# A change to a kernel

A Trainium2 kernel in raw Bass. Each change is traced through the code before it is run; then its result is given, and at the end why.

## The inputs

From the reference program:

~~~python
D_MODEL = 1024
BATCH = 1
SEQ = 1024
DEPTH = 1
DSA_HEADS = D_MODEL // 128
DSA_HEAD_DIM = 64
DSA_LATENT = D_MODEL // 8
IDX_HEADS = 4
IDX_DIM = 32
TOPK_MAX = 256
DIFF_HEADS = D_MODEL // 256
DIFF_QK_DIM = 64
DIFF_V_DIM = 2 * DIFF_QK_DIM
DSA_OUT = DSA_HEADS * DSA_HEAD_DIM
DIFF_OUT = DIFF_HEADS * DIFF_V_DIM
MIX_WIDTH = DSA_OUT + DIFF_OUT
IN_SPLITS = (DSA_HEADS * DSA_HEAD_DIM,
             DSA_LATENT,
             IDX_HEADS * IDX_DIM,
             IDX_DIM,
             IDX_HEADS,
             DIFF_HEADS * 2 * DIFF_QK_DIM,
             DIFF_HEADS * 2 * DIFF_QK_DIM,
             DIFF_HEADS * DIFF_V_DIM)
IN_WIDTH = sum(IN_SPLITS)
Q_BLOCK = 128
N_GROUPS = 4
EXPERTS_PER_GROUP = 8
N_EXPERTS = N_GROUPS * EXPERTS_PER_GROUP
EXPERT_TOPK = 2
D_EXPERT = D_MODEL // 4
EPS = 1e-6
kernel_name = "hybrid_dsa_diffattn_hmoe_block"
_drawn_inputs = setup_inputs
def setup_inputs(seed: int = 0) -> dict:
    key = jax.random.key(seed)
    ks = jax.random.split(key, 26)
    f32 = jnp.float32
    D = D_MODEL
    def nrm(k, shape, std):
        return jax.random.normal(k, shape, f32) * std
    def gain(k, shape):
        return 1.0 + 0.05 * jax.random.normal(k, shape, f32)
    return {
        "x": nrm(ks[0], (BATCH, SEQ, D), 1.0),
        "c": nrm(ks[1], (BATCH, D), 1.0),
        "w_ada": nrm(ks[2], (DEPTH, D, 6 * D), 0.5 * D ** -0.5),
        "b_ada": nrm(ks[3], (DEPTH, 6 * D), 0.02),
        "g_attn": gain(ks[4], (DEPTH, D)),
        "w_in": nrm(ks[5], (DEPTH, D, IN_WIDTH), D ** -0.5),
        "g_kv": gain(ks[6], (DEPTH, DSA_LATENT)),
        "w_uk": nrm(ks[7], (DEPTH, DSA_HEADS, DSA_LATENT, DSA_HEAD_DIM), DSA_LATENT ** -0.5),
        "w_uv": nrm(ks[8], (DEPTH, DSA_HEADS, DSA_LATENT, DSA_HEAD_DIM), DSA_LATENT ** -0.5),
        "lam_q1": nrm(ks[9], (DEPTH, DIFF_QK_DIM), 0.1),
        "lam_k1": nrm(ks[10], (DEPTH, DIFF_QK_DIM), 0.1),
        "lam_q2": nrm(ks[11], (DEPTH, DIFF_QK_DIM), 0.1),
        "lam_k2": nrm(ks[12], (DEPTH, DIFF_QK_DIM), 0.1),
        "g_sub": gain(ks[13], (DEPTH, DIFF_V_DIM)),
        "w_out": nrm(ks[14], (DEPTH, MIX_WIDTH, D), MIX_WIDTH ** -0.5),
        "g_moe": gain(ks[15], (DEPTH, D)),
        "w_group": nrm(ks[16], (DEPTH, D, N_GROUPS), D ** -0.5),
        "b_group": nrm(ks[17], (DEPTH, N_GROUPS), 0.01),
        "w_router": nrm(ks[18], (DEPTH, D, N_EXPERTS), D ** -0.5),
        "b_router": nrm(ks[19], (DEPTH, N_EXPERTS), 0.01),
        "w_gate": nrm(ks[20], (DEPTH, N_EXPERTS, D, D_EXPERT), D ** -0.5),
        "w_up": nrm(ks[21], (DEPTH, N_EXPERTS, D, D_EXPERT), D ** -0.5),
        "w_down": nrm(ks[22], (DEPTH, N_EXPERTS, D_EXPERT, D), D_EXPERT ** -0.5),
        "g_final": gain(ks[23], (D,)),
    }
def setup_inputs(seed=0):
    import zlib
    import numpy as np
    out = dict(_drawn_inputs(seed))
    spreads = {}
    factors = {'g_kv': 7.386,
     'lam_q1': 8.0,
     'lam_k1': 8.0,
     'lam_k2': 43.744,
     'g_sub': 5.134,
     'g_moe': 3.457,
     'b_group': 8.0,
     'b_router': 8.0,
     'lam_q2': 8.0}
    for name, (base, spread) in spreads.items():
        noise = np.random.default_rng([zlib.crc32(name.encode()), seed]).standard_normal(out[name].shape)
        drawn = base * np.exp(spread * noise) if base else spread * noise
        out[name] = __import__('jax').numpy.asarray(drawn.astype(out[name].dtype))
    for name, factor in factors.items():
        out[name] = (out[name] * factor).astype(out[name].dtype)
    return out
~~~

## The kernel

This version passes the check below. Parts that the changes do not touch are left out, as marked.

~~~python
import math
from contextlib import ExitStack
import concourse.bass as bass
from concourse import mybir
F32 = mybir.dt.float32
I32 = mybir.dt.int32
U32 = mybir.dt.uint32
ALU = mybir.AluOpType
ACT = mybir.ActivationFunctionType
AX_X = mybir.AxisListType.X
P = 128
BANK = 512
def tile_at(i):
    return ("diff", "dsa")[i // 32], i // 8 % 4, 7 - i % 8
def groups_of(i):
# ... lines 16 to 21 stand in the diff
                 g_sub, w_out, g_moe, w_group, b_group, w_router, b_router, w_gate, w_up, w_down, g_final, out):
    _, S, D = x.shape
    T = S // P
    KC = D // P
    _, NH, LAT, DH = w_uk.shape
    DV = g_sub.shape[1]
    QD = lam_q1.shape[1]
# ... lines 29 to 33 left out
    IH = 4
    ID = 32
    OFF_LAT = NH * DH
    OFF_FQ = OFF_LAT + LAT + IH * ID + ID + IH
    NIDX = OFF_FQ - OFF_LAT
    DIFF = (w_in.shape[2] - OFF_FQ) // 3
    NDIFF = DIFF // DV
    TOPK = min(256, S // 4)
# ... lines 42 to 46 left out
    FIXED = 4
    WIDE = 10
    PAIRS = (NE - FIXED - WIDE) // 2
    EXTRA = 3
    RING = 5
    NOV = 21
    BODY = FIXED + WIDE + PAIRS
    NSTEP = BODY + EXTRA
# ... lines 55 to 66 stand in the diff
    while len(order) < BODY:
        order += [a for a in (next(wide, None), next(paired, None)) if a is not None]
    order += list(range(BODY, NSTEP))
    first_w, at = [], 0
    for tile in order:
        first_w.append(at)
        at += 2 if FIXED + WIDE <= tile < BODY else 1
    first_w.append(at)
    assert NSTEP % 2 == 0 and (NOV - EXTRA) % 2 == 0
    assert NH == 2 * UNITS and NDIFF == UNITS and DE == 256 and NE == 32 and NG == 4 and T0 == 2
    sel_tiles = list(range(T0, T))
    sc_off, at = {}, 0
    for t in sel_tiles:
        sc_off[t] = at
# ... lines 81 to 86 stand in the diff
    ctx = ExitStack()
    with ctx:
        def sb(name, shape, dt=F32):
            return ctx.enter_context(nc.sbuf_tensor(name, shape, dt))
        def sem(name):
            return ctx.enter_context(nc.semaphore(name))
        class Chain:
            def __init__(self, eng, s):
                self.eng, self.s, self.base, self.n = eng, s, 0, 0
            def __call__(self, ins):
                ins.then_inc(self.s, 1)
                self.n += 1
                self.eng.wait_ge(self.s, self.base + self.n)
            def loop(self, u, per):
                self.start = self.n if isinstance(self.base, int) and self.base == 0 else self.start
                self.base, self.n, self.per = self.start + u * per, 0, per
            def leave(self, times, late=0):
                assert self.n == self.per - late, (self.n, self.per, late)
                self.n, self.base = self.start + times * self.per - late, 0
        HT = sb("HT", [P, KC, S])
        QKV = sb("QKV", [P, 6 * 4096])
        X = sb("X", [P, 8192])
        SC = sb("SC", [P, SCW])
        BIAS = sb("BIAS", [P, 3, S])
        R = sb("R", [P, S])
        ident = sb("ident", [P, P])
        ones = sb("ones", [P, P])
        before = sb("before", [P, P])
# ... lines 115 to 124 left out
        gkv = sb("gkv", [P, LAT])
        gsub = sb("gsub", [P, DV])
        lam2 = sb("lam2", [P, 4])
        wuk = sb("wuk", [P, NH, DH])
        wuv = sb("wuv", [P, NH, DH])
        wgr = sb("wgr", [P, KC, NR])
# ... lines 131 to 136 stand in the diff
        rin = sb("rin", [P, 4, 2])
        osb = sb("osb", [P, 2, P])
        osq = sb("osq", [P, P])
# ... lines 140 to 146 left out
        eid = sb("eid", [P, NE], I32)
        tie = sb("tie", [P, NE])
        ovi = sb("ovi", [P, NOV + 2], I32)
        PS = ctx.enter_context(nc.psum_tensor("PS", [P, 8, BANK], F32))
        vrows = BIAS[0:MODC + 2 * KC, 0, 0:P]
        lamv = BIAS[:, 1, 0:4 * QD].rearrange("p (a n) -> p a n", a=4)
# ... lines 153 to 163 stand in the diff
        WS = X[:, 5 * S:7 * S].rearrange("p (a j n) -> p a j n", a=2, j=KC)
        zero_rows = X[:, 7 * S:8 * S]
        k_at = {"dsa": 0, "diff": 4 * 4096}
        q_at = {"dsa": 2 * 4096, "diff": 3 * 4096}
        vd = QKV[:, 4096:2 * 4096].rearrange("p (t n) -> p t n", t=T)
        vf = QKV[:, 5 * 4096:6 * 4096]
        HF = HT[:, :, :].rearrange("p k n -> p (k n)")
        sc_buf = [X[:, 2 * S * n:2 * S * (n + 1)].rearrange("p (m n) -> p m n", m=2) for n in range(3)]
        PT = X[:, 6 * S:8 * S].rearrange("p (g n) -> p g n", g=4)
        wo = QKV[:, 3 * 4096:5 * 4096].rearrange("p (k n) -> p k n", k=KC)
        mod_rows = QKV[:, 5 * 4096:6 * 4096]
# ... lines 175 to 190 left out
        sel_tmp = [[BIAS[:, i, :] for i in range(3)], [X[:, S * i:S * (i + 1)] for i in (2, 3, 4)]]
        def dist(t):
            return R[:, S - P * (t + 1):S]
        consts, pchain = sem("consts"), sem("pchain")
        small_in = sem("small_in")
        x_in = [sem(f"x_in{i}") for i in range(T // 2)]
# ... lines 197 to 205 stand in the diff
        cols_ps, cols_sb, cexp_done, cact_done = sem("cols_ps"), sem("cols_sb"), sem("cexp_done"), sem("cact_done")
        sq_done, rstd_done, xn_done = sem("sq_done"), sem("rstd_done"), sem("xn_done")
        xt_ps, xt_act, xt_dve, aff_done = sem("xt_ps"), sem("xt_act"), sem("xt_dve"), sem("aff_done")
        wcopy = sem("wcopy")
        iqk_ps, iqk_sb, lat_ps, lat_sb, lat_sq, lat_rstd, ckv_done = (
            sem(n) for n in ("iqk_ps", "iqk_sb", "lat_ps", "lat_sb", "lat_sq", "lat_rstd", "ckv_done"))
        ckvT_ps, ckvT_sb = sem("ckvT_ps"), sem("ckvT_sb")
        ix_ps, ix_relu, ix_acc, ix_mask = sem("ix_ps"), sem("ix_relu"), sem("ix_acc"), sem("ix_mask")
        kv_ps, kv_sb, pj_ps, pj_sb = sem("kv_ps"), sem("kv_sb"), sem("pj_ps"), sem("pj_sb")
        dchain, sel_done = sem("dchain"), sem("sel_done")
        qk_done, bias_diff, bias_dsa, max_done, exp_done, probs_done = (
            sem(n) for n in ("qk_done", "bias_diff", "bias_dsa", "max_done", "exp_done", "probs_done"))
        tr_done, pt_act, pt_dve, pv_done = (sem(n) for n in ("tr_done", "pt_act", "pt_dve", "pv_done"))
        o_square, o_rstd, o_done, ot_done, ot_copied, half_copied = (
            sem(n) for n in ("o_square", "o_rstd", "o_done", "ot_done", "ot_copied", "half_copied"))
        wo_in, gf_in = sem("wo_in"), sem("gf_in")
        op_ps, x2_done, x2_sq, x2_rstd, h2_done = (
            sem(n) for n in ("op_ps", "x2_done", "x2_sq", "x2_rstd", "h2_done"))
        h2_out = [sem(f"h2_out{i}") for i in range(2)]
        h2T_ps, h2T_sb, lg_ps, lg_sb = (sem(n) for n in ("h2T_ps", "h2T_sb", "lg_ps", "lg_sb"))
        gexp_done, gmax_done, e2_in, e2_done, sel_ps, sel_in = (
            sem(n) for n in ("gexp_done", "gmax_done", "e2_in", "e2_done", "sel_ps", "sel_in"))
        oh_done, lst_ps, route_done = sem("oh_done"), sem("lst_ps"), sem("route_done")
        gu_in = [sem(f"gu_in{i}") for i in range(RING)]
        dn_in = [sem(f"dn_in{i}") for i in range(RING)]
        xg_in = [sem(f"xg_in{i}") for i in range(2)]
        y_out = [sem(f"y_out{i}") for i in range(2)]
        idx_done, t_ps, t_sb, gu_ps, sg_done, hid_done, ht_ps, ht_sb, dn_ps, y_sb, rows_out = (
            sem(n) for n in ("idx_done", "t_ps", "t_sb", "gu_ps", "sg_done", "hid_done", "ht_ps",
                             "ht_sb", "dn_ps", "y_sb", "rows_out"))
        yg_in = [sem(f"yg_in{i}") for i in range(4)]
        cb_done, fin_sq, fin_rstd, fin_done, fin_out = (
            sem(n) for n in ("cb_done", "fin_sq", "fin_rstd", "fin_done", "fin_out"))
# ... lines 239 to 247 left out
        hh_done, x2_half = sem("hh_done"), sem("x2_half")
# ... lines 249 to 267 left out
        def gate_up_load(sp, e, b):
            for dst, src in ((gu_at[b][:, 0:2048], wg_d), (gu_at[b][:, 2048:4096], wu_d)):
                sp.dma_start(dst, src[bass.ds(e, 1)].rearrange("o p n -> (o p) n")).then_inc(gu_in[b], 16)
        def down_load(sp, e, b):
            sp.dma_start(dn_at[b], wd_d[bass.ds(e, 1)].rearrange("o p n -> (o p) n")).then_inc(dn_in[b], 16)
        eid_done = sem("eid_done")
        passed, zero_done, fill_out = sem("passed"), sem("zero_done"), sem("fill_out")
        def settle(eng):
            eng.sem_inc(passed, 1)
        block = ctx.enter_context(nc.Block())
        @block.sync
        def _(sp):
            sp.dma_start(vrows[0:MODC, :], b_ada[0, 0:2 * D].rearrange("(j p) -> j p", p=P)).then_inc(vec_in, 16)
            for i, v in enumerate((c, g_attn)):
# ... lines 282 to 290 left out
            def b_load(r):
                sp.dma_start(brow[:, r % 2, :], b_ada[:, BANK * (4 + r):BANK * (5 + r)]).then_inc(b_in[r % 2], 16)
            for i in range(4):
                ada_load(i)
            for r in range(2):
                b_load(r)
            for i in range(4):
# ... lines 298 to 309 stand in the diff
                    ada_load(8 + r)
            for i in range(2, 4):
# ... lines 312 to 319 stand in the diff
                    sp.dma_start(WS[:, b], win_d[:, :, bass.ds(a * (2 * P) + (OFF_FQ + P * (b - 4)), P)]
                                 ).then_inc(ws_in[b], 16)
                    sp.dma_start(y_dram[bass.ds(a * (2 * P) + (BODY + NOV - 16 + b) * P, P), :], zero_rows
# ... lines 323 to 330 stand in the diff
            sp.wait_ge(pv_done, GROUPS[NA])
            for t in range(T):
                sp.dma_start(XT[:, t, :], x_d[t]).then_inc(x_in[min(t, 1)], 16)
                if t == 0:
                    sp.dma_start(mod_rows[:, D:4 * D], mod_dram[:, D:4 * D].partition_broadcast(P).rearrange(
# ... lines 336 to 349 left out
            def store(n, row, b):
                sp.wait_ge(y_sb, n + 1)
                sp.dma_start(y_dram[bass.ds(row, P), :], ysb[b]).then_inc(y_out[b], 16)
            def expert_of(w):
                step = max(n for n in range(NSTEP) if first_w[n] <= w)
                tile, half = order[step], w - first_w[step]
# ... lines 356 to 388 left out
            with sp.Fori(0, (NOV - EXTRA) // 2) as i:
                for b in range(2):
                    with sp.If(n_ov > 2 * i + (b + EXTRA)):
# ... lines 392 to 395 left out
                        sp.wait_ge(y_out[b], i * 16 + 16 * (NSTEP // 2 + 1))
                        settle(sp)
            for b in range(2):
                sp.wait_ge(y_out[b], 16 * (NSTEP // 2))
# ... lines 400 to 405 left out
        def _(pool):
            link = Chain(pool, pchain)
            pool.memset(ident[:, :], 0.0).then_inc(pchain, 1)
# ... lines 409 to 413 left out
            pool.memset(ones[:, :], 1.0).then_inc(consts, 1)
# ... lines 415 to 425 left out
            pool.affine_select(out=R[:, :], in_=R[:, :], compare_op=ALU.is_ge, fill=NEG, base=S - P,
                               pattern=[[-1, S]], channel_multiplier=1).then_inc(consts, 1)
# ... lines 428 to 431 left out
            rstd(0, T, D).then_inc(rstd_done, 1)
            pool.wait_ge(wi_in, 16)
            for k in range(4):
                pool.tensor_copy(WIK[:, :, ID * k:ID * (k + 1)], WI[:, :, LAT + IH * ID:LAT + IH * ID + ID]
                                 ).then_inc(wcopy, 1)
# ... lines 437 to 444 stand in the diff
                for j in range(KC):
                    pool.tensor_scalar(w[:, j, :], w[:, j, :], cact[:, j:j + 1], 0.0, ALU.mult, ALU.add
                                       ).then_inc(pchain, 1)
                link.n += KC
                pool.wait_ge(pchain, link.n)
                for n in (4, 2):
                    link(pool.tensor_tensor(w[:, 0:n, :], w[:, 0:n, :], w[:, n:2 * n, :], ALU.add))
                pool.tensor_tensor(w[:, 0, :], w[:, 0, :], w[:, 1, :], ALU.add).then_inc(acc_pool, 1)
            for r in (4, 5):
                chunk_sums(r)
# ... lines 455 to 468 stand in the diff
            def dsa_bias(j):
                i, m = NA // 2 + j // 2, j % 2
                _, u, t = tile_at(i)
                w = P * (t + 1)
                src = SC[:, sc_off[t]:sc_off[t] + w] if t >= T0 else dist(t)
                pool.wait_ge(max_done, NA + j - 2 if j >= 2 else 2 * T * (UNITS - 1))
# ... lines 475 to 482 left out
            for i, t in enumerate(sel_tiles):
                w = P * (t + 1)
                sc = SC[:, sc_off[t]:sc_off[t] + w]
                above, _, run = (a[:, 0:w] for a in sel_tmp[i % 2])
                pool.wait_ge(sel_kept, i + 1)
# ... lines 488 to 490 left out
            pool.wait_ge(sel_done, NS)
# ... lines 492 to 554 left out
            for t in range(T):
                pool.wait_ge(fin_sq, t + 1)
                rstd(3 * T + t, 1, D).then_inc(fin_rstd, 1)
# ... lines 558 to 560 left out
        def _(act):
# ... lines 562 to 571 left out
            act.activation(cexp[:, :], cols[:, MODC:MODC + KC], ACT.Exp, scale=-1.0).then_inc(cexp_done, 1)
            for t in range(T):
# ... lines 574 to 576 left out
                act.activation(BIAS[:, 2, :], XT[:, t, :], ACT.Square, accum_out=ss[:, t:t + 1]).then_inc(sq_done, 1)
            act.dma_start(wuk[:, :, :], w_uk[0].rearrange("h c d -> c h d")).then_inc(small_in, 16)
            act.dma_start(wuv[:, :, :], w_uv[0].rearrange("h c d -> c h d")).then_inc(small_in, 16)
# ... lines 580 to 582 left out
            for g in range(0, 2 * KC, 2):
                act.wait_ge(xt_ps, g + 1)
                act.activation(HT[:, g // 2, 0:BANK], PS[:, g % 4, :], ACT.Identity, bias=mod[:, g // 2:g // 2 + 1],
# ... lines 586 to 601 stand in the diff
                    act.wait_ge(lat_sq, t)
                act.activation(BIAS[:, 2, 0:LAT], X[:, 2 * S + LAT * t:2 * S + LAT * (t + 1)], ACT.Square,
                               accum_out=ss[:, T + t:T + t + 1]).then_inc(lat_sq, 1)
            for n in range(IH * NS):
                t = sel_tiles[n // IH]
                act.wait_ge(ix_ps, n + 1)
# ... lines 608 to 636 stand in the diff
                act.activation(sc, sc, ACT.Exp, bias=nmx[:, i % 4, m:m + 1], scale=-1.0,
                               accum_out=rs[:, i % 4, m:m + 1]).then_inc(exp_done, 1)
            def keep_turned(i, j):
# ... lines 640 to 644 left out
                act.activation(PT[:, g % 4, 0:w], PS[:, 4 + g % 2, 0:w], ACT.Copy).then_inc(pt_act, 1)
# ... lines 646 to 653 left out
            def copy_out(i):
                _, u, t = tile_at(i)
                act.wait_ge(ot_done, i + 1)
                act.activation(HT[:, UNITS + u, P * t:P * (t + 1)], PS[:, 6 + i % 2, 256:384], ACT.Copy
                               ).then_inc(ot_copied, 1)
            def copy_half(h):
                act.wait_ge(pv_done, GROUPS[NA // 2 + 4 * h + 4])
                act.activation(HT[:, h // 2, BANK * (1 - h % 2):BANK * (2 - h % 2)], PS[:, 6 + h % 2, :], ACT.Copy
                               ).then_inc(half_copied, 1)
# ... lines 663 to 669 stand in the diff
                    if not on_dve(GROUPS[i] + j):
                        keep_turned(i, j)
                if 2 <= i < NA // 2 + 2:
                    copy_out(i - 2)
                elif i > NA // 2 and i % 4 == 0:
# ... lines 675 to 745 left out
        def _(dve):
# ... lines 747 to 757 left out
            def ada_sums(b, count):
                w = ada[b]
# ... lines 760 to 762 left out
                                                  in1=w[:, 0, :], op0=ALU.mult, op1=ALU.add))
                dve.sem_inc(count, 1)
# ... lines 765 to 773 stand in the diff
                dve.wait_ge(ada_in[i], 16)
                ada_sums(i, acc_cols)
# ... lines 776 to 780 left out
            for g in range(1, 2 * KC, 2):
                dve.wait_ge(xt_ps, g + 1)
# ... lines 783 to 797 left out
            for t in range(T):
                dve.wait_ge(lat_ps, t + 1)
                dve.tensor_copy(ckv[:, LAT * t:LAT * (t + 1)], PS[:, 4 + t % 2, 0:LAT]).then_inc(lat_sb, 1)
                dve.tensor_scalar(iw[:, t, :], PS[:, 4 + t % 2, LAT:LAT + IH], IH ** -0.5, None, ALU.mult
                                  ).then_inc(lat_sb, 1)
            dve.wait_ge(lat_sb, 2 * T)
            for n in range(IH * NS):
                t, h = sel_tiles[n // IH], n % IH
                w = P * (t + 1)
                dst = SC[:, sc_off[t]:sc_off[t] + w]
                dve.wait_ge(ix_relu, n + 1)
                if h == 0:
                    dve.tensor_scalar(dst, RL[:, n % 2, 0:w], iw[:, t, h:h + 1], None, ALU.mult).then_inc(ix_acc, 1)
                else:
# ... lines 812 to 819 stand in the diff
                                         scalar=ss[:, T + t:T + t + 1], in1=gkv[:, :], op0=ALU.mult, op1=ALU.mult
                                         ).then_inc(ckv_done, 1)
# ... lines 822 to 855 stand in the diff
                sc = SC[:, sc_off[t]:sc_off[t] + w]
                above, on, run = (a[:, 0:w] for a in sel_tmp[i % 2])
                th = thr.bitcast(F32)[:, i:i + 1]
                if i >= 2:
                    dve.wait_ge(sel_done, i - 1)
                dve.tensor_scalar(above, sc, th, 0.0, ALU.is_gt, ALU.add, accum_out=cnt[:, 1, i:i + 1]
                                  ).then_inc(dchain, 1)
                link.n += 1
                link(dve.tensor_scalar(on, sc, th, None, ALU.is_equal))
                dve.tensor_scalar(cnt[:, 1, i:i + 1], cnt[:, 1, i:i + 1], -1.0, float(TOPK), ALU.mult, ALU.add
                                  ).then_inc(dchain, 1)
                link.n += 1
                link(dve.tensor_tensor_scan(run, dist(t), on, 0.0, ALU.max, ALU.add))
                dve.scalar_tensor_tensor(out=run, in0=run, scalar=cnt[:, 1, i:i + 1], in1=on, op0=ALU.is_le,
                                         op1=ALU.mult).then_inc(sel_kept, 1)
            def score(i, m):
# ... lines 872 to 879 left out
                c0 = S - w if i < NA // 2 else 0
# ... lines 881 to 884 left out
            def normalize(i):
# ... lines 886 to 893 left out
                dve.tensor_scalar(rin[:, r, 1:2], rin[:, r, 1:2], lam2[:, 0:1], None, ALU.mult).then_inc(dchain, 1)
# ... lines 895 to 905 left out
            def sub_norm(i):
# ... lines 907 to 910 left out
                dve.scalar_tensor_tensor(out=osb[:, b, :], in0=PS[:, 6 + b, 0:DV], scalar=oss[:, 2 + b:3 + b],
                                         in1=gsub[:, :], op0=ALU.mult, op1=ALU.mult).then_inc(o_done, 1)
            dve.wait_ge(sel_done, NS)
            for i in range(2):
# ... lines 915 to 921 stand in the diff
                    if on_dve(GROUPS[i] + j):
                        keep_turned(i, j)
# ... lines 924 to 937 left out
            for t in range(T + 2):
# ... lines 939 to 950 left out
                if t < T:
                    for h in range(2):
                        n = 2 * t + h
                        part = slice(BANK * h, BANK * (h + 1))
# ... lines 955 to 978 left out
            em, tmp, carry, ri, past = rbig[0], rbig[1], rbig[5], rbig[6], rbig[7]
# ... lines 980 to 1009 left out
            n_ov, ov_end, ov_base, key_e, place, cap, base, jump = (ovc[:, i, :] for i in range(8))
# ... lines 1011 to 1146 left out
        def _(pe):
# ... lines 1148 to 1150 left out
            pe.transpose(PS[:, 6, 0:nv], vrows, ident[0:nv, 0:nv]).then_inc(cols_ps, 1)
            pe.wait_ge(xn_done, T)
            for g in range(2 * KC):
                j, half = g // 2, g % 2
                if g >= 4:
                    pe.wait_ge(xt_act if half == 0 else xt_dve, (g - 4) // 2 + 1)
# ... lines 1157 to 1159 left out
                end.then_inc(xt_ps, 1)
# ... lines 1161 to 1170 left out
            for n in range(4):
                for j in range(KC):
                    end = pe.matmul(PS[:, n, :], WI[:, j, LAT:LAT + P] if n < 2 else WIK[:, j, :],
                                     HT[:, j, BANK * (n % 2):BANK * (n % 2 + 1)], start=(j == 0), stop=(j == KC - 1))
                end.then_inc(iqk_ps, 1)
            def ada_row(r):
                if r >= 4:
                    pe.wait_ge(acc_pool, r - 3)
                else:
# ... lines 1180 to 1187 stand in the diff
            for r in range(4):
                ada_row(r)
            for t in range(T):
                if t >= 2:
                    pe.wait_ge(lat_sb, 2 * (t - 1))
                for j in range(KC):
# ... lines 1194 to 1228 stand in the diff
                                     start=(j == 0), stop=(j == KC - 1))
                end.then_inc(pj_ps, 1)
            def project_rows(b, half):
                for i in range(4):
                    t = 4 * half + i
                    for j in range(KC):
# ... lines 1235 to 1254 stand in the diff
                kind, u, t = tile_at(i)
                w, n = P * (t + 1), score_bank(i)
                if i >= 1:
                    pe.wait_ge(max_done, score_banks_free(i))
                for c0 in range(0, w, BANK):
                    c1 = min(c0 + BANK, w)
# ... lines 1261 to 1272 left out
            def turn(i, j):
# ... lines 1274 to 1277 left out
                for m in range(1 if i < NA // 2 else 2):
                    for b in range(b0, b1):
                        c0 = P * (b - b0 + m * (b1 - b0))
# ... lines 1281 to 1283 left out
            def pv(i, j):
# ... lines 1285 to 1295 left out
                for b in range(b0, b1):
# ... lines 1297 to 1300 left out
                    for m in range(2):
                        c0, v0 = P * (b - b0 + m * (b1 - b0)), DH * (2 * u + m)
# ... lines 1303 to 1449 left out
~~~

## The check

Each version is built for the chip and then run in the instruction-level simulator with its race detector on. The run must end, and the outputs must be finite and agree with the reference within bounds. A version can fail by a data race, a semaphore race, a deadlock, NaN or inf, wrong values, a read of memory that it has not written, or a refusal by the build. The simulator fills memory that was never written with NaN and refuses most reads of bytes that still belong to an earlier tile.

## Change 1, to the kernel above

~~~diff
--- before.py
+++ after.py
@@ -16,6 +16,8 @@
     kind, _, t = tile_at(i)
     step = 4 if kind == "diff" else 2
     return [(b, min(b + step, t + 1)) for b in range(0, t + 1, step)]
+def behind(p):
+    return 3 + 9 * p // 5
 def on_dve(g):
     return g % 3 == 2
 def hybrid_layer(nc, x, c, w_ada, b_ada, g_attn, w_in, g_kv, w_uk, w_uv, lam_q1, lam_k1, lam_q2, lam_k2,
@@ -55,12 +57,14 @@
     NT = BODY + NOV
     MODC = 2 * KC
     NROW = 6 * D // BANK - 4
+    HALVES = 2 * (3 * DIFF + NH * DH) // P
+    KV = NH + T
     UNITS = 4
     NA = 2 * UNITS * T
     GROUPS = [0]
     for i in range(NA):
         GROUPS.append(GROUPS[-1] + len(groups_of(i)))
-    assert D == 1024 and S == 1024 and DH == 64 and QD == 64 and DV == 128 and LAT == 128
+    assert HALVES == 32 and KV == 16 and D == 1024 and S == 1024 and DH == 64 and QD == 64 and DV == 128 and LAT == 128
     wide = iter(range(FIXED, FIXED + WIDE))
     paired = iter(range(FIXED + WIDE, BODY))
     order = list(range(FIXED))
@@ -81,6 +85,8 @@
         at += P * (t + 1)
     SCW = at
     NS = len(sel_tiles)
+    ONACT = 2
+    ONDVE = NS - ONACT
     h2_dram = nc.dram_tensor("h2_rows", [S, D], F32, kind="Internal").ap()
     mod_dram = nc.dram_tensor("modulation_row", [1, NROW * BANK], F32, kind="Internal").ap()
     y_dram = nc.dram_tensor("expert_rows", [NT * P, D], F32, kind="Internal").ap()
@@ -131,6 +137,8 @@
         bgr = sb("bgr", [P, NR])
         iw = sb("iw", [P, T, IH])
         tk = sb("tk", [P, 6, NS], U32)
+        lim = sb("lim", [P, NS])
+        up = sb("up", [P, 8, ONACT], U32)
         cnt = sb("cnt", [P, 2, NS])
         nmx = sb("nmx", [P, 4, 2])
         rs = sb("rs", [P, 4, 2])
@@ -153,11 +161,11 @@
         ada = [QKV[:, 4096 * i:4096 * (i + 1)].rearrange("p (j n) -> p j n", j=KC) for i in range(4)]
         WI = QKV[:, 4 * 4096:4 * 4096 + KC * NIDX].rearrange("p (j n) -> p j n", j=KC)
         brow = QKV[0:1, 18720:18720 + 2 * BANK].rearrange("p (a n) -> p a n", a=2)
-        mrow = QKV[0:1, 22560:22560 + 2 * BANK].rearrange("p (a n) -> p a n", a=2)
+        mrow = [QKV[0:1, a:a + BANK] for a in (22560, 23072, 23584, 19744)]
         WIK = QKV[:, 5 * 4096:5 * 4096 + KC * P].rearrange("p (j n) -> p j n", j=KC)
         WD = QKV[:, 5 * 4096 + 1024:5 * 4096 + 1024 + KC * (LAT + IH)].rearrange("p (j n) -> p j n", j=KC)
         XT = X[:, :].rearrange("p (t d) -> p t d", t=T)
-        iqT = [X[:, S * i:S * (i + 1)] for i in (0, 5, 6, 7)]
+        iqT = X[:, 0:S]
         ikT = X[:, S:2 * S]
         ckvT, ckv = X[:, 0:S], X[:, 2 * S:3 * S]
         RL = X[:, 3 * S:5 * S].rearrange("p (a n) -> p a n", a=2)
@@ -197,9 +205,9 @@
         ada_in = [sem(f"ada_in{i}") for i in range(4)]
         vec_in, acc_cols, ada_done, acc_rows, acc_pool, arow_ps, arow_sb = (
             sem(n) for n in ("vec_in", "acc_cols", "ada_done", "acc_rows", "acc_pool", "arow_ps", "arow_sb"))
-        b_in, row_out = [sem(f"b_in{i}") for i in range(2)], [sem(f"row_out{i}") for i in range(2)]
+        b_in, row_out = [sem(f"b_in{i}") for i in range(2)], [sem(f"row_out{i}") for i in range(4)]
         oht_done, place_done = sem("oht_done"), sem("place_done")
-        iq_zero, sel_kept = sem("iq_zero"), sem("sel_kept")
+        sel_kept, trial_set, act_counted = sem("sel_kept"), sem("trial_set"), sem("act_counted")
         mod_rows_in, gmoe_in, rows_done = sem("mod_rows_in"), sem("gmoe_in"), sem("rows_done")
         wi_in, ws_in = sem("wi_in"), [sem(f"ws_in{i}") for i in range(2)]
         lam_ready, lam_exp, op_sb = sem("lam_ready"), sem("lam_exp"), sem("op_sb")
@@ -298,12 +306,12 @@
                 sp.wait_ge(ada_done, i + 1)
                 ada_load(4 + i)
             for r in range(NROW):
-                if r == 6:
-                    sp.wait_ge(ix_ps, IH * NS)
+                if r == 4:
+                    sp.wait_ge(xt_ps, 2 * KC)
                     for i in range(2):
                         sp.dma_start(WS[:, i], win_d[:, :, P * i:P * (i + 1)]).then_inc(ws_in[i], 16)
                 sp.wait_ge(arow_sb, r + 1)
-                sp.dma_start(mod_dram[:, BANK * r:BANK * (r + 1)], mrow[:, r % 2, :]).then_inc(row_out[r % 2], 16)
+                sp.dma_start(mod_dram[:, BANK * r:BANK * (r + 1)], mrow[r % 4]).then_inc(row_out[r % 4], 16)
                 if r + 2 < NROW:
                     b_load(r + 2)
                 if r + 4 < NROW:
@@ -312,8 +320,8 @@
                 sp.wait_ge(pj_ps, 2 * (i - 1))
                 sp.dma_start(WS[:, i % 2], win_d[:, :, P * i:P * (i + 1)]).then_inc(ws_in[i % 2], 16)
             sp.wait_ge(zero_done, 1)
-            for j in range(NOV - 12):
-                sp.dma_start(y_dram[(BODY + j) * P:(BODY + j + 1) * P, :], zero_rows).then_inc(fill_out, 16)
+            for j in range(NOV - EXTRA - 12):
+                sp.dma_start(y_dram[(NSTEP + j) * P:(NSTEP + j + 1) * P, :], zero_rows).then_inc(fill_out, 16)
             with sp.Fori(2, 8) as a:
                 for b in range(2):
                     sp.wait_ge(pj_ps, 4 * a + 2 * b - 2)
@@ -323,8 +331,8 @@
                                  ).then_inc(fill_out, 16)
             sp.wait_ge(qk_done, NA)
             sp.dma_start(wo, w_out[0].rearrange("(k p) n -> p k n", p=P)).then_inc(wo_in, 16)
-            for i in range(2):
-                sp.wait_ge(row_out[i], 8 * NROW)
+            for i in range(4):
+                sp.wait_ge(row_out[i], 4 * NROW)
             sp.wait_ge(pv_done, GROUPS[NA // 2])
             sp.dma_start(mod_rows[:, 0:D], mod_dram[:, 0:D].partition_broadcast(P).rearrange("p o n -> p (o n)")
                          ).then_inc(vec_in, 16)
@@ -437,8 +445,7 @@
             pool.tensor_copy(WD[:, :, 0:LAT], WI[:, :, 0:LAT]).then_inc(wcopy, 1)
             pool.tensor_copy(WD[:, :, LAT:LAT + IH], WI[:, :, NIDX - IH:NIDX]).then_inc(wcopy, 1)
             pool.wait_ge(xt_ps, 2 * KC)
-            for iq in iqT:
-                pool.memset(iq, 0.0).then_inc(iq_zero, 1)
+            pool.memset(zero_rows, 0.0).then_inc(zero_done, 1)
             def chunk_sums(r):
                 w = ada[r % 4]
                 pool.wait_ge(ada_in[r % 4], 16 * (r // 4 + 2))
@@ -455,14 +462,12 @@
             pool.wait_ge(lat_sq, T)
             rstd(T, T, LAT).then_inc(lat_rstd, 1)
             chunk_sums(6)
+            chunk_sums(7)
             for i, t in enumerate(sel_tiles):
                 pool.wait_ge(ix_acc, IH * (i + 1))
                 diag = SC[:, sc_off[t] + P * t:sc_off[t] + P * (t + 1)]
                 pool.affine_select(out=diag, in_=diag, compare_op=ALU.is_ge, fill=LOW, base=0,
                                    pattern=[[-1, P]], channel_multiplier=1).then_inc(ix_mask, 1)
-            chunk_sums(7)
-            pool.wait_ge(ix_ps, IH * NS)
-            pool.memset(zero_rows, 0.0).then_inc(zero_done, 1)
             def diff_bias(u):
                 pool.tensor_scalar(BIAS[:, u % 2, :], R[:, :], 2.0 ** (-8 * (u + 1) / NDIFF), 0.0, ALU.mult, ALU.add
                                    ).then_inc(bias_diff, 1)
@@ -586,16 +591,10 @@
                                scale=sc1[:, g // 2:g // 2 + 1]).then_inc(xt_act, 1)
             act.wait_ge(lam_ready, 2)
             act.activation(lam2[:, 2:4], lam2[:, 0:2], ACT.Exp).then_inc(lam_exp, 1)
-            act.wait_ge(iq_zero, IH)
             for n in range(4):
                 act.wait_ge(iqk_ps, n + 1)
-                part = slice(BANK * (n % 2), BANK * (n % 2 + 1))
-                if n < 2:
-                    for h in range(IH):
-                        rows_h = slice(ID * h, ID * (h + 1))
-                        act.activation(iqT[h][rows_h, part], PS[rows_h, n, :], ACT.Copy).then_inc(iqk_sb, 1)
-                else:
-                    act.activation(ikT[:, part], PS[:, n, :], ACT.Copy).then_inc(iqk_sb, 1)
+                act.activation((iqT if n < 2 else ikT)[:, BANK * (n % 2):BANK * (n % 2 + 1)], PS[:, n, :], ACT.Copy
+                               ).then_inc(iqk_sb, 1)
             for t in range(T):
                 act.wait_ge(lat_sb, 2 * t + 2)
                 if t:
@@ -608,29 +607,52 @@
                 if n >= 2:
                     act.wait_ge(ix_acc, n - 1)
                 act.activation(RL[:, n % 2, 0:P * (t + 1)],
-                               PS[:, 2 * (n % 2):2 * (n % 2) + 2, :].rearrange("p a n -> p (a n)")[:, 0:P * (t + 1)],
+                               PS[:, 2 * (n % IH):2 * (n % IH) + 2, :].rearrange("p a n -> p (a n)")[:, 0:P * (t + 1)],
                                ACT.Relu, scale=ID ** -0.5).then_inc(ix_relu, 1)
-            for n in range(2):
-                act.wait_ge(ckvT_ps, n + 1)
-                act.activation(ckvT[:, BANK * n:BANK * (n + 1)], PS[:, 4 + n, :], ACT.Copy).then_inc(ckvT_sb, 1)
-            for n in range(2 * UNITS):
+            for r in range(4, NROW):
+                act.wait_ge(arow_ps, r + 1)
+                act.wait_ge(row_out[r % 4], 16)
+                act.activation(mrow[r % 4], PS[0:1, 6 + r % 2, :], ACT.Copy).then_inc(arow_sb, 1)
+            def keep_projected(p):
+                if p == HALVES // 2:
+                    for i in range(4):
+                        act.wait_ge(row_out[i], 4 * NROW)
+                at = 2 * 4096 + BANK * p
+                act.wait_ge(pj_ps, p + 1)
+                act.activation(QKV[:, at:at + BANK], PS[:, p % 4, :], ACT.Copy, scale=DH ** -0.5 if p < HALVES // 2 else 1.0
+                               ).then_inc(pj_sb, 1)
+            def keep_kv(n):
+                dst = QKV[:, k_at["dsa"] + BANK * n:k_at["dsa"] + BANK * (n + 1)] if n < 2 * UNITS else vd[:, n - 2 * UNITS, :]
                 act.wait_ge(kv_ps, n + 1)
-                act.activation(QKV[:, k_at["dsa"] + BANK * n:k_at["dsa"] + BANK * (n + 1)], PS[:, 4 + n % 2, :], ACT.Copy).then_inc(kv_sb, 1)
-            for t in range(T):
-                act.wait_ge(kv_ps, 2 * UNITS + t + 1)
-                act.activation(vd[:, t, :], PS[:, 4 + t % 2, :], ACT.Copy).then_inc(kv_sb, 1)
-            for r in (6, 7):
-                act.wait_ge(arow_ps, r + 1)
-                act.wait_ge(row_out[r % 2], 16 * (r // 2))
-                act.activation(mrow[:, r % 2, :], PS[0:1, 6 + r % 2, :], ACT.Copy).then_inc(arow_sb, 1)
-            for i in range(2):
-                act.wait_ge(row_out[i], 8 * NROW)
-            for a0, a1, scale in ((0, 4, DH ** -0.5), (4, 8, 1.0)):
-                with act.Fori(a0, a1) as a:
-                    for n in range(4):
-                        act.wait_ge(pj_ps, 4 * a + n + 1)
-                        act.activation(QKV[:, bass.ds(a * (4 * BANK) + (2 * 4096 + BANK * n), BANK)], PS[:, n, :],
-                                       ACT.Copy, scale=scale).then_inc(pj_sb, 1)
+                act.activation(dst, PS[:, 4 + n % 2, :], ACT.Copy).then_inc(kv_sb, 1)
+            act.wait_ge(ix_acc, IH * NS)
+            act.wait_ge(ix_mask, NS)
+            for step in range(32):
+                act.wait_ge(trial_set, step + 1)
+                for k in range(ONACT):
+                    i, n = ONDVE + k, ONACT * step + k
+                    t = sel_tiles[i]
+                    w = P * (t + 1)
+                    if n >= 2:
+                        act.wait_ge(act_counted, n - 1)
+                    act.activation(RL[:, n % 2, 0:w], SC[:, sc_off[t]:sc_off[t] + w], ACT.Sign,
+                                   bias=tk[:, 4, i:i + 1].bitcast(F32), scale=-1.0, accum_out=cnt[:, 0, i:i + 1]
+                                   ).then_inc(act_counted, 1)
+                if step == 1:
+                    for n in range(2):
+                        act.wait_ge(ckvT_ps, n + 1)
+                        act.activation(ckvT[:, BANK * n:BANK * (n + 1)], PS[:, 4 + n, :], ACT.Copy
+                                       ).then_inc(ckvT_sb, 1)
+                for p in range(HALVES):
+                    if behind(p) == step:
+                        keep_projected(p)
+                        if 2 <= p < KV + 2:
+                            keep_kv(p - 2)
+            for p in range(HALVES):
+                if behind(p) >= 32:
+                    keep_projected(p)
+                    if 2 <= p < KV + 2:
+                        keep_kv(p - 2)
             def exp(i, m):
                 sc = sc_buf[i % 3][:, m, 0:P * (tile_at(i)[2] + 1)]
                 act.wait_ge(max_done, 2 * i + m + 1)
@@ -663,7 +685,7 @@
             for i in range(2):
                 for m in range(2):
                     exp(i, m)
-            act.wait_ge(fill_out, 16 * NOV)
+            act.wait_ge(fill_out, 16 * (NOV - EXTRA))
             for i in range(NA):
                 n = len(groups_of(i))
                 for j in range(min(n, 2)):
@@ -765,9 +787,7 @@
             def keep_row(r):
                 dve.wait_ge(arow_ps, r + 1)
                 dve.wait_ge(b_in[r % 2], 16 * (r // 2 + 1))
-                if r >= 2:
-                    dve.wait_ge(row_out[r % 2], 16 * (r // 2))
-                dve.tensor_tensor(mrow[:, r % 2, :], PS[0:1, 6 + r % 2, :], brow[:, r % 2, :], ALU.add
+                dve.tensor_tensor(mrow[r % 4], PS[0:1, 6 + r % 2, :], brow[:, r % 2, :], ALU.add
                                   ).then_inc(arow_sb, 1)
             dve.wait_ge(cact_done, 1)
             for i in range(4):
@@ -812,8 +832,6 @@
                     dve.wait_ge(ix_acc, n)
                     dve.scalar_tensor_tensor(out=dst, in0=RL[:, n % 2, 0:w], scalar=iw[:, t, h:h + 1], in1=dst,
                                              op0=ALU.mult, op1=ALU.add).then_inc(ix_acc, 1)
-                if n in (19, 23):
-                    keep_row(4 if n == 19 else 5)
             dve.wait_ge(lat_rstd, 1)
             for t in range(T):
                 dve.scalar_tensor_tensor(out=ckv[:, LAT * t:LAT * (t + 1)], in0=ckv[:, LAT * t:LAT * (t + 1)],
@@ -822,34 +840,60 @@
             u_, bit, trial, mask, thr, keep = (tk[:, i, :] for i in range(6))
             link(dve.memset(u_.bitcast(F32), 0.0))
             link(dve.memset(bit.bitcast(F32), -0.0))
+            for i, t in enumerate(sel_tiles):
+                w = P * (t + 1)
+                dve.memset(lim[:, i:i + 1], float(w - TOPK if i < ONDVE else w - 2 * TOPK + 1)).then_inc(dchain, 1)
+            link.n += NS
             dve.wait_ge(ix_mask, NS)
-            def threshold(src, beside=None):
-                if beside is not None:
-                    beside.then_inc(dchain, 1)
-                    link.n += 1
+            def threshold(src, done, value):
                 link(dve.tensor_scalar(mask.bitcast(I32), src.bitcast(I32), 31, -1, ALU.arith_shift_right,
                                        ALU.bitwise_xor))
-                link(dve.scalar_tensor_tensor(out=thr.bitcast(I32), in0=mask.bitcast(I32), scalar=-2147483648,
-                                              in1=src.bitcast(I32), op0=ALU.bitwise_or, op1=ALU.bitwise_xor))
-            with dve.Fori(0, 8) as it:
-                link.loop(it, 4 * (6 + NS))
-                for _ in range(4):
-                    link(dve.tensor_tensor(trial, u_, bit, ALU.bitwise_or))
-                    threshold(trial, dve.tensor_scalar(bit, bit, 1, None, ALU.logical_shift_right))
-                    for i, t in enumerate(sel_tiles):
-                        w = P * (t + 1)
-                        if i >= 3:
-                            dve.wait_ge(dchain, link.base + (link.n + i - 2))
-                        dve.tensor_scalar(BIAS[:, i % 3, 0:w], SC[:, sc_off[t]:sc_off[t] + w],
-                                          thr.bitcast(F32)[:, i:i + 1], 0.0, ALU.is_ge, ALU.add,
-                                          accum_out=cnt[:, 0, i:i + 1]).then_inc(dchain, 1)
-                    link.n += NS
-                    dve.wait_ge(dchain, link.base + link.n)
-                    link(dve.tensor_scalar(keep, cnt[:, 0, :], float(TOPK), None, ALU.is_ge))
-                    settle(dve)
-                    link(dve.copy_predicated(u_, keep, trial))
-            link.leave(8)
-            threshold(u_)
+                dve.scalar_tensor_tensor(out=thr.bitcast(I32), in0=mask.bitcast(I32), scalar=-2147483648,
+                                         in1=src.bitcast(I32), op0=ALU.bitwise_or, op1=ALU.bitwise_xor
+                                         ).then_inc(done, 1)
+                dve.wait_ge(done, value)
+            for step in range(32):
+                link(dve.tensor_tensor(trial, u_, bit, ALU.bitwise_or))
+                threshold(trial, trial_set, step + 1)
+                for i, t in enumerate(sel_tiles[:ONDVE]):
+                    w = P * (t + 1)
+                    if i >= 3:
+                        dve.wait_ge(dchain, link.n + i - 2)
+                    dve.tensor_scalar(BIAS[:, i % 3, 0:w], SC[:, sc_off[t]:sc_off[t] + w],
+                                      thr.bitcast(F32)[:, i:i + 1], 0.0, ALU.is_lt, ALU.add,
+                                      accum_out=cnt[:, 0, i:i + 1]).then_inc(dchain, 1)
+                link.n += ONDVE
+                dve.tensor_scalar(bit, bit, 1, None, ALU.logical_shift_right).then_inc(dchain, 1)
+                link.n += 1
+                dve.wait_ge(dchain, link.n)
+                dve.wait_ge(act_counted, ONACT * (step + 1))
+                link(dve.tensor_tensor(keep, cnt[:, 0, :], lim[:, :], ALU.is_le))
+                link(dve.copy_predicated(u_, keep, trial))
+            threshold(u_, trial_set, 33)
+            for k in range(ONACT):
+                i, t = ONDVE + k, sel_tiles[ONDVE + k]
+                w = P * (t + 1)
+                dve.tensor_scalar(BIAS[:, k, 0:w], SC[:, sc_off[t]:sc_off[t] + w], thr.bitcast(F32)[:, i:i + 1], 0.0,
+                                  ALU.is_gt, ALU.add, accum_out=cnt[:, 0, i:i + 1]).then_inc(dchain, 1)
+            link.n += ONACT
+            ua = u_[:, ONDVE:NS]
+            lo, lo1, hi, carry, hi1, hi2, lo2, nxt = (up[:, i, :] for i in range(8))
+            for a, b, op in ((lo, 0xFFFF, ALU.bitwise_and), (hi, 16, ALU.logical_shift_right)):
+                dve.tensor_scalar(a, ua, b, None, op).then_inc(dchain, 1)
+            link.n += 2
+            dve.wait_ge(dchain, link.n)
+            link(dve.tensor_scalar(lo1.bitcast(I32), lo.bitcast(I32), 1, None, ALU.add))
+            link(dve.tensor_scalar(carry, lo1, 16, None, ALU.logical_shift_right))
+            link(dve.tensor_tensor(hi1.bitcast(I32), hi.bitcast(I32), carry.bitcast(I32), ALU.add))
+            link(dve.tensor_scalar(hi2, hi1, 16, None, ALU.logical_shift_left))
+            link(dve.tensor_scalar(lo2, lo1, 0xFFFF, None, ALU.bitwise_and))
+            link(dve.tensor_tensor(nxt, hi2, lo2, ALU.bitwise_or))
+            link(dve.tensor_scalar(keep[:, ONDVE:NS], cnt[:, 0, ONDVE:NS], float(TOPK), None, ALU.is_ge))
+            link(dve.copy_predicated(ua, keep[:, ONDVE:NS], nxt))
+            threshold(u_, trial_set, 34)
+            link(dve.tensor_scalar(mask.bitcast(I32), thr.bitcast(I32), 0x7FFFFFFF, None, ALU.bitwise_and))
+            link(dve.tensor_scalar(trial.bitcast(F32), mask.bitcast(I32), 8388608.0, None, ALU.is_ge))
+            link(dve.tensor_tensor(thr.bitcast(F32), thr.bitcast(F32), trial.bitcast(F32), ALU.mult))
             dve.wait_ge(ckvT_ps, 2)
             for i, t in enumerate(sel_tiles):
                 w = P * (t + 1)
@@ -915,7 +959,7 @@
                 for m in range(2):
                     score(i, m)
             normalize(0)
-            dve.wait_ge(fill_out, 16 * NOV)
+            dve.wait_ge(fill_out, 16 * (NOV - EXTRA))
             for i in range(NA):
                 n = len(groups_of(i))
                 for j in range(min(n, 2)):
@@ -1180,8 +1224,8 @@
                     pe.wait_ge(acc_rows, r + 1)
                 if r >= 2:
                     pe.wait_ge(arow_sb, r - 1)
-                end = pe.matmul(PS[0:1, 6 + r % 2, :], ones[:, 0:1], ada[r % 4][:, 0, :], start=True, stop=(r < 6))
-                if r >= 6:
+                end = pe.matmul(PS[0:1, 6 + r % 2, :], ones[:, 0:1], ada[r % 4][:, 0, :], start=True, stop=(r < 4))
+                if r >= 4:
                     pe.wait_ge(b_in[r % 2], 16 * (r // 2 + 1))
                     end = pe.matmul(PS[0:1, 6 + r % 2, :], ones[0:1, 0:1], brow[:, r % 2, :], start=False, stop=True)
                 end.then_inc(arow_ps, 1)
@@ -1194,35 +1238,24 @@
                     end = pe.matmul(PS[:, 4 + t % 2, 0:LAT + IH], HT[:, j, P * t:P * (t + 1)], WD[:, j, :],
                                      start=(j == 0), stop=(j == KC - 1))
                 end.then_inc(lat_ps, 1)
-            pe.wait_ge(iqk_sb, 2 * IH + 2)
-            for n in range(IH * NS):
-                t, h = sel_tiles[n // IH], n % IH
+            pe.wait_ge(iqk_sb, 4)
+            pe.wait_ge(lat_sb, 2 * T)
+            pe.wait_ge(arow_sb, 4)
+            for i, t in enumerate(sel_tiles):
                 w = P * (t + 1)
-                if n >= 2:
-                    pe.wait_ge(ix_relu, n - 1)
                 for c0 in range(0, w, BANK):
                     c1 = min(c0 + BANK, w)
-                    end = pe.matmul(PS[:, 2 * (n % 2) + c0 // BANK, 0:c1 - c0], iqT[h][:, P * t:P * (t + 1)],
-                                    ikT[:, c0:c1], start=True, stop=True)
-                end.then_inc(ix_ps, 1)
-                if n in (17, 21):
-                    ada_row(4 + (17, 21).index(n))
-            pe.wait_ge(ckv_done, T)
-            for n in range(2):
-                for i in range(4):
-                    end = pe.transpose(PS[:, 4 + n, P * i:P * (i + 1)], ckv[:, P * (4 * n + i):P * (4 * n + i + 1)],
-                                        ident[:, :])
-                end.then_inc(ckvT_ps, 1)
-            pe.wait_ge(ckvT_sb, 2)
-            for n in range(2 * UNITS):
-                if n >= 2:
-                    pe.wait_ge(kv_sb, n - 1)
-                pe.matmul(PS[:, 4 + n % 2, :], wuk[:, n // 2 * 2:n // 2 * 2 + 2, :].rearrange("p h d -> p (h d)"),
-                          ckvT[:, BANK * (n % 2):BANK * (n % 2 + 1)], start=True, stop=True).then_inc(kv_ps, 1)
-            for t in range(T):
-                pe.wait_ge(kv_sb, 2 * UNITS + t - 1)
-                pe.matmul(PS[:, 4 + t % 2, :], ckvT[:, P * t:P * (t + 1)],
-                          wuv[:, :, :].rearrange("p h d -> p (h d)"), start=True, stop=True).then_inc(kv_ps, 1)
+                    for h in range(IH):
+                        if i >= 1 and c0 == 0:
+                            pe.wait_ge(ix_relu, IH * (i - 1) + h + 1)
+                        rows_h = slice(ID * h, ID * (h + 1))
+                        end = pe.matmul(PS[:, 2 * h + c0 // BANK, 0:c1 - c0], iqT[rows_h, P * t:P * (t + 1)],
+                                        ikT[rows_h, c0:c1], start=True, stop=True)
+                        if c1 == w:
+                            end.then_inc(ix_ps, 1)
+            pe.wait_ge(ix_relu, IH * NS)
+            for r in range(4, NROW):
+                ada_row(r)
             def project(b, half):
                 for j in range(KC):
                     end = pe.matmul(PS[:, 2 * b + half, :], WS[:, b, j, :], HT[:, j, BANK * half:BANK * (half + 1)],
@@ -1235,20 +1268,36 @@
                         end = pe.matmul(PS[:, 2 * b + half, P * i:P * (i + 1)], HT[:, j, P * t:P * (t + 1)],
                                          WS[:, b, j, :], start=(j == 0), stop=(j == KC - 1))
                 end.then_inc(pj_ps, 1)
-            for r in (6, 7):
-                ada_row(r)
-            pe.wait_ge(ix_relu, IH * NS)
-            for b in range(2):
-                pe.wait_ge(ws_in[b], 16)
-                for half in range(2):
-                    project(b, half)
-            for a0, a1, what in ((1, 6, project), (6, 8, project_rows)):
-                with pe.Fori(a0, a1) as a:
-                    for b in range(2):
-                        pe.wait_ge(ws_in[b], a * 16 + 16)
-                        for half in range(2):
-                            pe.wait_ge(pj_sb, a * 4 + (2 * b + half - 3))
-                            what(b, half)
+            def turn_latent():
+                pe.wait_ge(ckv_done, T)
+                for n in range(2):
+                    for i in range(4):
+                        end = pe.transpose(PS[:, 4 + n, P * i:P * (i + 1)], ckv[:, P * (4 * n + i):P * (4 * n + i + 1)],
+                                            ident[:, :])
+                    end.then_inc(ckvT_ps, 1)
+            def keys_values(n):
+                if n < 2:
+                    pe.wait_ge(ckvT_sb, 2)
+                else:
+                    pe.wait_ge(kv_sb, n - 1)
+                if n < 2 * UNITS:
+                    pe.matmul(PS[:, 4 + n % 2, :], wuk[:, n // 2 * 2:n // 2 * 2 + 2, :].rearrange("p h d -> p (h d)"),
+                              ckvT[:, BANK * (n % 2):BANK * (n % 2 + 1)], start=True, stop=True).then_inc(kv_ps, 1)
+                else:
+                    t = n - 2 * UNITS
+                    pe.matmul(PS[:, 4 + n % 2, :], ckvT[:, P * t:P * (t + 1)],
+                              wuv[:, :, :].rearrange("p h d -> p (h d)"), start=True, stop=True).then_inc(kv_ps, 1)
+            for p in range(HALVES):
+                slab = p // 2
+                if p % 2 == 0:
+                    pe.wait_ge(ws_in[slab % 2], 16 * (slab // 2 + 1))
+                if p >= 4:
+                    pe.wait_ge(pj_sb, p - 3)
+                (project if slab < 12 else project_rows)(slab % 2, p % 2)
+                if p == 0:
+                    turn_latent()
+                elif 2 <= p < KV + 2:
+                    keys_values(p - 2)
             pe.wait_ge(kv_sb, 2 * UNITS + T)
             pe.wait_ge(pj_sb, 32)
             def qk(i):
~~~

### Trace

1. Hunks in order.
- `behind(p)`; `HALVES`=2·(3·512+512)/128=32, `KV`=16; `ONACT`=2, `ONDVE`=4 (NS=6).
- New tiles `lim`, `up`.
- `mrow` becomes four 512-word slots in QKV, with four `row_out` semaphores.
- `iqT` shrinks to X[0:S]; `iq_zero` goes; `trial_set` and `act_counted` arrive.
- SP: WS loads move to r==4 behind `xt_ps`; fewer zero fills.
- Pool: zero memset and chunk 7 move earlier.
- ACT: plain iq copies, relu over eight banks, rows 4..7, Sign counts interleaved with projection and KV copies.
- DVE: row 4/5 work removed; unrolled threshold search with a correction.
- PE: K=32 indexer matmuls, rows 4..7 biased on PE, interleaved projections.

2. QKV layout. NIDX=292, so WI covers 16384..18720, brow ends at 19744, WIK starts at 20480 and WD covers 21504..22560. The slots 22560, 23072, 23584 (end 24096) and 19744 (end 20256) overlap none of these or each other. DVE fills rows 0..3, one slot each, so the dropped `row_out` wait had no reuse left to guard. ACT's rows 4..7 wait `row_out[r % 4], 16`, the first store of that slot.

3. Can two engines' increments of `arow_sb` mix? DVE gives 1..4. ACT's first needs `arow_ps` 5, from `ada_row(4)`, which PE issues after `pe.wait_ge(arow_sb, 4)`. They are ordered.
Biases: `b_load(4)` goes out at SP r=2, after `arow_sb` 3, when DVE has read brow[0]. `b_load(6)` goes out at r=4 after `arow_sb` 5, hence after PE read brow[0] for row 4. PE waits `b_in[0]` for 48, then 64. No cycle: SP's r==4 wait needs only the 16 groups of transposes. Each `row_out[i]` reaches 32=4·NROW.

4. Early use of X. WS is X[5S:7S], zero_rows X[7S:8S]; both lay under XT. `xt_ps` 16 says every transpose finished, and those followed `xn_done` T. RL ends at 5S and the old iqT copies at 5..7 are gone. ACT's iqT write follows `iqk_ps`, a PE matmul behind the transposes; the removed `iq_zero` wait left nothing uncovered.

5. Indexer. `iqT[rows_h]` and `ikT[rows_h]` start at 0/32/64/96, legal row tiles. WIK holds four copies of the key weights, so each 32-row group of ikT has the keys. Head h writes banks 2h and 2h+1, so different row tiles never share a bank, which is the hazard the Trainium skill's PSUM page warns about. Bank occupants before: banks 0..3 by `iqk_sb` 4, 4..5 by `lat_sb` 2T, 6..7 by `arow_sb` 4.
For tile i≥1, c0=0, head h waits `ix_relu` 4(i-1)+h+1; the c0=512 bank of that head, where tile i-1 used it, was read by the same relu. For w=1024, `ix_ps` rises in the second pass in head order. The TensorE page says MATMULs complete in program order, so the count names the right head. ACT reads 2·(n%4), matching.
Afterwards `ix_relu` 24 guards the reuse of 6, 7 and 0..5.

6. Pool order. chunk_sums(7) needs ada_in[3]=48, the load SP issues after `arow_sb` 4, which depends on no later Pool work. The masks then proceed. No cycle.

7. Interleaving. behind: p=0→3, 1→4, 2→6, 3→8, 16→31, 17→33; so p=17..31 drain after the loop.
PE: p0, latent transposes, p1, p2, kv0 (waits `ckvT_sb` 2), p3, kv1, p4 (`pj_sb` 1), kv2 (`kv_sb` 1).
ACT: step 1 issues its Signs, then waits `ckvT_ps` 2. Those transposes need `ckv_done`, which DVE gives before the search, and slab 0, loaded at r==4. At p=2 ACT waits `pj_ps` 3 and `kv_ps` 1, neither needing anything ACT gives later. Middle, p=10: PE needs `pj_sb` 7 and kv8 needs `kv_sb` 7; ACT gives those at p=6 and p=8, while it asks only for `pj_ps` 10 and kv7 at p=9. Last: p=31 needs `pj_sb` 28. kv15 is kept at p=17. No deadlock.
Banks: projections p%4 with copy p-4 awaited, KV 4 and 5; `ckvT_sb` 2 frees both.

8. Destinations. p writes 8192+512p. p<16 covers ada[2] and ada[3]; kv covers ada[0] and ada[1]. All ada reads end before `arow_ps` 8, which ACT waited. p=16 enters WI/brow/mrow, guarded by four `row_out` waits. Scale changes at p=16, rows layout at slab 12, equal to the old loop bounds. ckvT overwrites iqT after `ckvT_ps`, behind all indexer matmuls.

9. WS reloads: SP's 4a+2b-2 equals the count after slab 2a+b-2. `ws_in` 16·(slab//2+1) matches.

10. Fills: 6 tiles at BODY+3..BODY+8 and 12 at BODY+9..BODY+20 make 18=NOV-EXTRA, the new wait. Tiles BODY..BODY+2 are in `order`, so they are steps that always run; the exact store lines are left out.

11. Search synchronisation. ACT reads thr after `trial_set` step+1; DVE rewrites thr only after `act_counted` 2(step+1). ACT's cnt columns 4, 5 are read after that wait and rewritten only after the next `trial_set`, behind DVE's linked comparison. RL halves: n waits `act_counted` n-1, the completion of n-2. ACT waited all `ix_acc` and `ix_mask`. BIAS[i%3]: i=3 waits the first count. `lim` is covered by the next link, which waits the total. `link.base` stays 0 with no loop, so absolute counts hold.

12. Search values. DVE: lt ≤ w-256 equals ge ≥ 256, unless thr is NaN, when lt is 0 and would be accepted. Does a trial reach NaN? That needs +inf or nearly so accepted first, or -max rejected. With t≥2 each row has at least 257 causal scores, so 256 finite scores exist and neither occurs.
ACT: A=lt-gt. Without ties A ≤ w-511 means gt ≥ 256. With one tie, gt ≥ 255, correct. With several ties 2gt+eq ≥ 511 can falsely reject the tied value only, leaving u one below it. Relu makes exact zeros, so this is real.
The correction then counts sc > thr; if ≥256, u+1 is taken in 16-bit halves, exact in fp32. For a zero tie u=0x7FFFFFFE gives next -0.0. If subnormals flush, u=0x7F7FFFFF gives next 0x7F800000, a subnormal thr, and the final multiply by (|bits| ≥ 8388608) makes it zero. Both branches land right.

13. Legality. Shifts and masks are raw-bit ops on U32 or I32 views; adds use I32 below 2^24. Sign takes a [P,1] fp32 bias. After the search, sel_tmp[1] over ckv and RL follows `ckvT_ps` 2 and the last `act_counted`. `lim` and `up` add 88 bytes per partition.

14. No fault was found. Riskiest access: ACT's Sign reading thr and writing cnt beside DVE, closed by `dve.wait_ge(act_counted, ONACT * (step + 1))`; next the zero ties, closed by the correction. Remaining risk lies in left-out lines. The forecast is a pass.

Verdict before the run: it passes the check (chance of passing: 82 in 100).

### Result

The version passed the check.

## Why change 1 passed

A near version failed with a semaphore race:

~~~text
SemaphoreRace: Activation (I-2305) waits for semaphore $120 row_out0 >= 16, which can be met by SP (I-75) (incremented it to 16) and also by SP (I-83) (incremented it to 32): on hardware the wait may pass after either.
~~~

From that version to this one (the hunks that bear on the fault; 7 others are left out):

~~~diff
--- before.py
+++ after.py
@@ -205,5 +206,5 @@
         vec_in, acc_cols, ada_done, acc_rows, acc_pool, arow_ps, arow_sb = (
             sem(n) for n in ("vec_in", "acc_cols", "ada_done", "acc_rows", "acc_pool", "arow_ps", "arow_sb"))
-        b_in, row_out = [sem(f"b_in{i}") for i in range(2)], [sem(f"row_out{i}") for i in range(2)]
+        b_in, row_out = [sem(f"b_in{i}") for i in range(2)], [sem(f"row_out{i}") for i in range(4)]
         oht_done, place_done = sem("oht_done"), sem("place_done")
         sel_kept, trial_set, act_counted = sem("sel_kept"), sem("trial_set"), sem("act_counted")
@@ -311,5 +312,5 @@
                         sp.dma_start(WS[:, i], win_d[:, :, P * i:P * (i + 1)]).then_inc(ws_in[i], 16)
                 sp.wait_ge(arow_sb, r + 1)
-                sp.dma_start(mod_dram[:, BANK * r:BANK * (r + 1)], mrow[r % 4]).then_inc(row_out[r % 2], 16)
+                sp.dma_start(mod_dram[:, BANK * r:BANK * (r + 1)], mrow[r % 4]).then_inc(row_out[r % 4], 16)
                 if r + 2 < NROW:
                     b_load(r + 2)
@@ -439,4 +445,6 @@
             pool.tensor_copy(WD[:, :, 0:LAT], WI[:, :, 0:LAT]).then_inc(wcopy, 1)
             pool.tensor_copy(WD[:, :, LAT:LAT + IH], WI[:, :, NIDX - IH:NIDX]).then_inc(wcopy, 1)
+            pool.wait_ge(xt_ps, 2 * KC)
+            pool.memset(zero_rows, 0.0).then_inc(zero_done, 1)
             def chunk_sums(r):
                 w = ada[r % 4]
~~~

The place most easily broken is ACT's reuse of the `mrow` slots for rows 4 to 7. The line that keeps it right is `act.wait_ge(row_out[r % 4], 16)`, with the store incrementing `row_out[r % 4]`. Each of the four semaphores then has one store, rows 0 to 3, that can raise it to 16. The second store on it, row r of 4 to 7, follows `sp.wait_ge(arow_sb, r + 1)`, which needs the very ACT copy that the wait guards.

The near version had four slots but two semaphores. Its ACT wait line is not printed; by the message an Activation wait, likely the one for r=4, asked `row_out0` for 16, while the stores of rows 0 and 2 both increment `row_out[0]` and nothing holds row 2's back until after the wait or until after row 0's increment. The message fits this: `row_out0 >= 16` met by I-75 (to 16) and I-83 (to 32), likely those two stores.

The rule comes from the message, and the Trainium skill's DMA page supports it: DMAs in flight that share a semaphore can fill each other's count. In the starting kernel the two-slot buffer's `row_out[r % 2]` wait preceded the next store on that semaphore, which protected it.

On a chip. No chip run of this version is shown, and a pass in the simulator leaves that open.

The trace in hindsight. The forecast was right.

Steps 2 and 3 decide the row path: step 2 gives one slot and one first store per wait, and step 3 finds that each `row_out[i]` reaches 32 (two stores of 16, with `NROW` 8). Neither says outright that the second store cannot be issued before ACT's wait; the `arow_sb` order closes it. Step 14 named the `act_counted` handshake as riskiest, not the shared-semaphore wait that the near version failed on.

Step 10's tiles BODY to BODY+2 rest on store lines left out, and step 12's masked entries on the unprinted value of `LOW`. The pass settles those doubts, and the search's tie handling, for this run's inputs only.

To carry over. When a staging buffer gains slots so that several DMA stores may be in flight, check that its completion semaphores grow with it: for each wait, list every DMA that can reach the count before the wait passes and is not ordered after the increments that the wait counts.
